# A change to a kernel

A Trainium2 kernel in raw Bass. Each change is traced through the code before it is run; then its result is given, and at the end why.

## The inputs

From the reference program:

~~~python
D_MODEL = 2048
BATCH = 1
SEQ = 256
DEPTH = 1
DEC_BATCH = 1
DEC_SEQ = 32
PAST_LEN = 128
CHUNK = 64
N_META = 16
D_RNN = 2560
N_RNN_BLOCKS = 16
RNN_BLOCK = D_RNN // N_RNN_BLOCKS
CONV_W = 4
LRU_C = 8.0
N_HEADS_M = 8
DV_M = D_MODEL // N_HEADS_M
DQK_M = DV_M // 2
HQK = N_HEADS_M * DQK_M
HV = N_HEADS_M * DV_M
N_GROUPS = 4
EXPERTS_PER_GROUP = 4
N_EXPERTS = N_GROUPS * EXPERTS_PER_GROUP
TOP_K_IN_GROUP = 2
D_EXPERT = 512
IN_SIZES = (D_RNN, D_RNN, HQK, HQK, HV, HV, 2 * N_HEADS_M, D_MODEL, D_MODEL)
N_IN = 2 * D_RNN + 2 * HQK + 2 * HV + 2 * N_HEADS_M + 2 * D_MODEL
EPS = 1e-6
kernel_name = "hawk_mlstm_hmoe_streaming_step"
F32 = jnp.float32
~~~

The reference program's inputs, by name, type and shape:

~~~text
x_prompt: float32 [1, 256, 2048]
x_sample: float32 [1, 32, 2048]
state_rglru_conv: float32 [1, 1, 3, 2560]
state_rglru_h: float32 [1, 1, 2560]
state_mlstm_C: float32 [1, 1, 8, 128, 256]
state_mlstm_n: float32 [1, 1, 8, 128]
state_mlstm_m: float32 [1, 1, 8]
meta_tokens: float32 [16, 2048]
norm1_w: float32 [1, 2048]
w_in: float32 [1, 2048, 15376]
b_gates: float32 [1, 16]
conv_w: float32 [1, 4, 2560]
conv_b: float32 [1, 2560]
rg_a_w: float32 [1, 16, 160, 160]
rg_a_b: float32 [1, 2560]
rg_x_w: float32 [1, 16, 160, 160]
rg_x_b: float32 [1, 2560]
rg_lambda: float32 [1, 2560]
mlstm_norm_w: float32 [1, 2048]
w_proj_rnn: float32 [1, 2560, 2048]
w_proj_mlstm: float32 [1, 2048, 2048]
w_out: float32 [1, 2048, 2048]
norm2_w: float32 [1, 2048]
w_router_group: float32 [1, 2048, 4]
b_router_group: float32 [1, 4]
w_router_expert: float32 [1, 2048, 16]
b_router_expert: float32 [1, 16]
w_exp_gate: float32 [1, 16, 2048, 512]
w_exp_up: float32 [1, 16, 2048, 512]
w_exp_down: float32 [1, 16, 512, 2048]
norm_f_w: float32 [2048]
~~~

## The kernel

This version passes the check below. Parts that the changes do not touch are left out, as marked.

~~~python
def build(nc, A, O):
    import concourse.bass as bass
    from concourse import mybir
    from contextlib import ExitStack
    F32, I32, F32R = mybir.dt.float32, mybir.dt.int32, mybir.dt.float32r
    ACT, ALU, AX = mybir.ActivationFunctionType, mybir.AluOpType, mybir.AxisListType
    P = 128
    NM, DM = A["meta_tokens"].shape
    NP, NS = A["x_prompt"].shape[1], A["x_sample"].shape[1]
    TP = NM + NP
    T = TP + NS
    DR = A["conv_w"].shape[2]
    CW = A["conv_w"].shape[1]
    NB, RB = A["rg_a_w"].shape[1], A["rg_a_w"].shape[2]
    NH, DQK, DV = A["state_mlstm_C"].shape[2:]
    NG, NE = A["w_router_group"].shape[2], A["w_router_expert"].shape[2]
    EG = NE // NG
    DE = A["w_exp_gate"].shape[3]
    EPS = 1e-6
    KD = DM // P
    KR = DR // P
    KE = DE // P
# ... lines 23 to 28 left out
    PADDED = T + 2 * (CW - 1)
# ... lines 30 to 37 left out
    CAP = P // 2
    NPAIR = NE // 2
    MAXR = -(-T // CAP)
# ... lines 41 to 53 left out
    with ctx:
        place = {}
        def sb(name, shape, dt=F32):
            place[name] = (nc.sbuf_base + 31) // 32 * 32
            return ctx.enter_context(nc.sbuf_tensor(name, shape, dt))
        def rounded(name, host, at, words):
            return nc.alloc_sbuf_tensor_at(name, [P, words], F32R, offset=place[host] + 4 * at)[:, :]
        def sem(name):
            return ctx.enter_context(nc.semaphore(name))
        def bcast(row):
            return row.partition_broadcast(P)
        UW = KD * 2 * P
        ring = sb("ring", [P, 4, UW])
        XNT = sb("XNT", [P, KD, T])
        OG = sb("OG", [P, KD, T])
        BW = 2 * T + 3 * DV
        HB = sb("HB", [P, NH, BW])
        XG = sb("XG", [P, 2 * KR, PADDED])
        ident = sb("ident", [P, P])
        ones = sb("ones", [P, P])
        before = sb("before", [P, P])
# ... lines 75 to 90 left out
        HALF = 3 * DM
# ... lines 92 to 107 left out
        DW = T + TP - P - NS + NL
        dw, hh, sq = ml(DW), ml(2 * T), ml(2 * T)
# ... lines 110 to 113 left out
        FREE_EARLY = (at[0] - 3 * DV) // T
        at[0] = rows0
        li, lf, bc, gg, wp, ws, t0, t1 = (ml(T)[0:NH] for _ in range(8))
# ... lines 117 to 123 stand in the diff
        bank = [ctx.enter_context(nc.psum_tensor(f"bank{i}", [P, 512], F32)) for i in range(8)]
        V_N1, V_N2, V_MN, V_CB = 0, KD, 2 * KD, 3 * KD
        V_AB, V_XB, V_LM = V_CB + KR, V_CB + 2 * KR, V_CB + 3 * KR
        V_CW, V_H0, V_CS = P, P + CW * KR, 2 * P
        SC = [(P, 0, TP, 0), (P, TP, TP - P, P), (NL, TP + TP - P, NL, 2 * P)]
        slot_full = [sem(f"slot_full{b}") for b in range(4)]
        groups_done, dve_evac, act_evac = sem("groups_done"), sem("dve_evac"), sem("act_evac")
        dve_steps, act_steps = sem("dve_steps"), sem("act_steps")
        n0b = sq[:, 0:P]
        diag8 = sb("diag8", [NH, 2 * NH])[:, :]
        zeros_i = sb("zeros_i", [P, (SLOTS + P) // P], I32)
# ... lines 135 to 137 left out
        xs = rounded("xs", "HB", DM, 2 * DM).rearrange("p (k e c) -> p k e c", k=KD, e=2)
        ysb = HBf[:, 3 * DM:5 * DM].rearrange("p (e n) -> p e n", e=2)
        def half(slot, c):
            return slot[:, c * HW:(c + 1) * HW].rearrange("p (k n) -> p k n", k=KE)
        HW = UW // 2
        w_raw = [ring[:, b, :] for b in range(4)]
        w_low = [rounded(f"w_low{b}", "ring", b * UW, UW) for b in range(4)]
        XKf = XGf[:, HALF:2 * HALF]
        w_high = [rounded(f"w_high{c}", "XNT" if c < 2 else "XG", (0 if c < 2 else HALF) + c % 2 * HW, HW)
                  .rearrange("p (k n) -> p k n", k=KE) for c in range(4)]
        HC = KE * CAP
# ... lines 149 to 156 stand in the diff
        hb_rounded = rounded("hb_rounded", "HB", 0, NH * BW).rearrange("p (h n) -> p h n", h=NH)
        xg_rounded = rounded("xg_rounded", "XG", 0, 2 * KR * PADDED).rearrange("p (k t) -> p k t", k=2 * KR)
        yr_high = rounded("yr_high", "XG", 0, KR * T).rearrange("p (k t) -> p k t", k=KR)
        ym_high = rounded("ym_high", "XG", KR * PADDED, KD * T).rearrange("p (k t) -> p k t", k=KD)
        out_t = XGf[:, HALF:HALF + KD * T].rearrange("p (k t) -> p k t", k=KD)
        CWORDS = KD * P
        ringf = ring[:, :, :].rearrange("p a b -> p (a b)")
        raw = [ringf[:, b * CWORDS:(b + 1) * CWORDS].rearrange("p (k n) -> p k n", k=KD) for b in range(4)]
        low_ = [rounded(f"low{b}", "ring", b * CWORDS, CWORDS) for b in range(4)]
        high_ = [rounded(f"high{b}", "ring", (4 + b) * CWORDS, CWORDS) for b in range(4)]
# ... lines 167 to 186 left out
        cmx = rt(2, 1)[:, 0, :]
# ... lines 188 to 205 left out
        N_OUT = N_PM + KD
        G_MOE = N_OUT + KD
        T_MG = N_PR + KD
        T_PM, T_OUT = T_MG + KD, T_MG + 2 * KD
        LOADS_MOE = [G_MOE // 4] * 4
# ... lines 211 to 215 left out
            if h_ + 3 < NH:
                ORDER += [("v", 2 * h_ + 6), ("v", 2 * h_ + 7)]
# ... lines 218 to 223 stand in the diff
        for t_ in range(T_OUT + KD):
            on_dve = KIND[t_] == "v" if t_ < N_PR else not T_MG <= t_ < T_PM
# ... lines 226 to 228 left out
        rounds_ready = sem("rounds_ready")
# ... lines 230 to 263 left out
        logits = sem("logits")
        chosen = sem("chosen")
# ... lines 266 to 272 stand in the diff
        t_rest = sem("t_rest")
        yr_split = sem("yr_split")
# ... lines 275 to 279 left out
        w_split = sem("w_split")
# ... lines 281 to 288 left out
        w_rest = sem("w_rest")
        halves_used = sem("halves_used")
# ... lines 291 to 297 stand in the diff
        ss_init = sem("ss_init")
        ss_done = sem("ss_done")
# ... lines 300 to 326 left out
        silu_done = sem("silu_done")
# ... lines 328 to 344 left out
        def wait_apart(eng, reached, counter, value):
            value = eng.to_reg(value)
            eng.wait_ge(reached, 1)
            eng.wait_ge(counter, value)
# ... lines 349 to 351 left out
            def step(self, ins, beside=None):
                ins.then_inc(self.counter, 1)
                self.n += 1
                if beside is None:
                    self.eng.wait_ge(self.counter, self.base + self.n)
                else:
                    wait_apart(self.eng, beside, self.counter, self.base + self.n)
# ... lines 359 to 366 left out
        def _(sp):
# ... lines 368 to 370 left out
            for name, k in (("norm1_w", KD), ("norm2_w", KD), ("mlstm_norm_w", KD), ("conv_b", KR),
                            ("rg_a_b", KR), ("rg_x_b", KR), ("rg_lambda", KR)):
                sp.dma_start(vstage[r:r + k, 0, :], rows_of(name, k)).then_inc(vec_loaded, 16)
                r += k
            sp.dma_start(vstage[0:CW * KR, 1, :], A["conv_w"][0].rearrange("w (k f) -> (w k) f", k=KR)).then_inc(vec_loaded, 16)
            sp.dma_start(vstage[CW * KR:VB_ROWS, 1, :], A["state_rglru_h"][0].rearrange("a (k f) -> (a k) f", k=KR)).then_inc(vec_loaded, 16)
            sp.dma_start(vstage[0:VC_ROWS, 2, :], A["state_rglru_conv"][0, 0].rearrange("w (k f) -> (w k) f", k=KR)).then_inc(vec_loaded, 16)
            def load_params():
                sp.dma_start(wgif[:, :, :], w_in[:, :, C_GIF:C_GIF + 2 * NH]).then_inc(par_loaded, 16)
                sp.dma_start(wrt[:, :, 0:NG], A["w_router_group"][0].rearrange("(p k) n -> p k n", p=P)).then_inc(par_loaded, 16)
                sp.dma_start(wrt[:, :, NG:NG + NE], A["w_router_expert"][0].rearrange("(p k) n -> p k n", p=P)).then_inc(par_loaded, 16)
                sp.dma_start(gates8[:, 2:4], A["b_gates"][0].rearrange("(c h) -> h c", h=NH), allow_slow_non_contiguous=True).then_inc(par_loaded, 16)
                sp.dma_start(gates8[:, 0:1], A["state_mlstm_m"][0].rearrange("a h -> h a"), allow_slow_non_contiguous=True).then_inc(par_loaded, 16)
                sp.dma_start(nst[:, 2 * NH:3 * NH], A["state_mlstm_n"][0, 0].rearrange("h k -> k h"), allow_slow_non_contiguous=True).then_inc(par_loaded, 16)
# ... lines 385 to 398 left out
            sp.wait_ge(x_loaded, 16 * 5)
            for n in range(G_MOE):
                if n >= 4:
                    sp.wait_ge(groups_done, n - 3)
                dst = ringf[:, n % 4 * CWORDS:(n % 4 + 1) * CWORDS]
                short = N_PR <= n < N_MG and (n - N_PR) % 5 == 4
                sp.dma_start(dst.rearrange("p (k n) -> p k n", k=KR - KD if short else KD), chunk(n)).then_inc(slot_full[n % 4], 16)
                if n == 3:
                    load_params()
            def expert_unit(e, k):
                if k < 4:
                    w, h = (w_eg if k < 2 else w_eu), KD // 2
                    return w[:, e, (k % 2) * h:(k % 2 + 1) * h, :].rearrange("p e k n -> p (e k) n")
                return w_ed[:, e, (k - 4) * (KE // 2):(k - 3) * (KE // 2), :].rearrange("p e k n -> p (e k) n")
            def unit_view(b, k):
                return ring[:, b, :].rearrange("p (k n) -> p k n", k=(KD // 2 if k < 4 else KE // 2))
            for b in (0, 2, 1, 3):
                sp.wait_ge(groups_done, G_MOE - 2 if b % 2 == 0 else G_MOE)
                if b == 2:
# ... lines 418 to 439 stand in the diff
                if t >= 4:
                    on_dve, count = EVAC[t - 4]
                    pe.wait_ge(dve_evac if on_dve else act_evac, count)
            def product(n, t, rhs_high, rhs_low, ready=None):
                pe.wait_ge(t_rest, n + 1)
                bank_free(t)
                hi, lo, dst = high[n % 4], low[n % 4], bank[t % 4][:, 0:T]
                for k in range(KD):
                    if ready is not None:
                        pe.wait_ge(ready, k + 1)
                    pe.matmul(dst, hi[:, k, :], rhs_high(k), start=(k == 0), stop=False)
                    pe.matmul(dst, hi[:, k, :], rhs_low(k), start=False, stop=False)
                    last = pe.matmul(dst, lo[:, k, :], rhs_high(k), start=False, stop=(k == KD - 1))
                last.then_inc(groups_done, 1)
# ... lines 454 to 478 left out
            last.then_inc(groups_done, 1)
# ... lines 480 to 530 left out
            def states(h):
                pe.wait_ge(kp_ready, h + 1)
                for c in range(2):
                    dst = bank[6][:, 0:DV] if c == 0 else bank[7][:, 0:1]
# ... lines 535 to 537 left out
                    dst = bank[6][:, DV:2 * DV] if c == 0 else bank[7][:, 1:2]
# ... lines 539 to 575 left out
            for g in range(KD // 4):
# ... lines 577 to 591 left out
                for j in range(4):
# ... lines 593 to 598 left out
                    last.then_inc(pr_done if j < 3 else groups_done, 1)
# ... lines 600 to 641 left out
                    pe.matmul(bank[5][0:n, i * NE:(i + 1) * NE], (before if j == i else ones)[0:m, 0:n],
                              picked[0:m, j, :], start=(j == 0), stop=(j == i))
            for j, (_, m) in enumerate(TT):
# ... lines 645 to 653 stand in the diff
                    for c in range(4):
# ... lines 655 to 710 stand in the diff
            def load_x(done):
                split = [(0, NM, P - NM), (P - NM, 0, P), (2 * P - NM, 0, PL)]
# ... lines 713 to 726 left out
            def split(n):
                act.wait_ge(slot_full[n % 4], (n // 4 + 1) * 16)
                act.activation(high[n % 4], raw[n % 4], ACT.Copy).then_inc(t_split, 1)
# ... lines 730 to 736 left out
            def evac(t):
                kind, k = KIND[t], INDEX[t]
                act.wait_ge(groups_done, t + 1)
                src = bank[t % 4]
                if kind == "xr":
                    act.activation(XG[:, k, CW - 1:CW - 1 + TP], src[:, 0:TP], ACT.Copy)
                    act.activation(XG[:, k, S0 + CW - 1:PADDED], src[:, TP:T], ACT.Copy).then_inc(act_evac, 1)
                elif kind == "gr":
                    act.activation(XG[:, KR + k, 0:T], src[:, 0:T], ACT.Copy).then_inc(act_evac, 1)
                elif kind == "q":
                    act.activation(HB[:, k, 0:T], src[:, 0:T], ACT.Copy).then_inc(act_evac, 1)
                elif kind == "k":
                    act.activation(HB[:, k, T:2 * T], src[:, 0:T], ACT.Copy, scale=float(DQK) ** -0.5).then_inc(act_evac, 1)
                elif kind == "v":
# ... lines 751 to 753 left out
                    act.activation(vT[u % 2], src[:, 0:T], ACT.Copy).then_inc(vt_ready, 1)
# ... lines 755 to 856 left out
            def evac_mg(i):
                act.wait_ge(groups_done, N_MG + i + 1)
                act.activation(XGf[:, i * T:(i + 1) * T], bank[(T_MG + i) % 4][:, 0:T], ACT.Sigmoid).then_inc(act_evac, 1)
            for n in range(N_MG, N_PM):
# ... lines 861 to 863 left out
                else:
                    act.wait_ge(groups_done, N_MG)
                k = n - N_MG
                act.activation(ym_high[:, k, :], HB[:, k // 2, (k % 2) * T:(k % 2 + 1) * T], ACT.Copy).then_inc(ym_split, 1)
            def split_mixed(i):
                act.wait_ge(dve_evac, EVAC[T_PM + i][1])
                act.activation(x_high[:, i, :], HB[:, i // 2, (2 + i % 2) * T:(3 + i % 2) * T], ACT.Copy).then_inc(mix_split, 1)
            for n in range(N_PM, N_OUT):
# ... lines 872 to 874 left out
                if n == N_PM + 1:
                    act.wait_ge(groups_done, N_PM)
# ... lines 877 to 882 left out
            for n in range(N_OUT, G_MOE):
                if n + 2 < G_MOE:
# ... lines 885 to 889 left out
            act.wait_ge(groups_done, G_MOE)
            for i, (t, n) in enumerate(TT):
                act.wait_ge(x2_ready, (i + 1) * (KD // 4))
                act.activation(junk2[0:n], xtok[0:n, i, :], ACT.Square, accum_out=small[0:n, 9 + i:10 + i]).then_inc(ss2_done, 1)
                act.wait_ge(ss2_done, i + 1)
            act.wait_ge(var2, 1)
            act.activation(small[:, 12:15], small[:, 12:15], ACT.Sqrt).then_inc(std2, 1)
# ... lines 897 to 943 stand in the diff
            act.wait_ge(fin_var, 1)
            act.activation(small[:, 21:24], small[:, 21:24], ACT.Sqrt).then_inc(fin_std, 1)
        @block.vector
        def _(v):
            own = Steps(v, dve_steps)
            step = own.step
            def log1p(e, s, s2, p):
                step(v.tensor_scalar(s, e, 2.0, None, ALU.add))
# ... lines 952 to 959 left out
            def root_mean(a, b, n_, ready, rooted):
                v.tensor_scalar(small[:, b:b + 3], small[:, a:a + 3], 1.0 / n_, EPS, ALU.mult, ALU.add).then_inc(ready, 1)
                v.wait_ge(rooted, 1)
            v.sem_inc(cn_ready, 1)
# ... lines 964 to 971 left out
            v.wait_ge(slot_full[0], 16)
            step(v.tensor_copy(high[0], raw[0]))
            v.tensor_tensor(low[0], raw[0], high[0].bitcast(F32), ALU.subtract).then_inc(t_rest, 1)
# ... lines 975 to 979 left out
            def rest(n):
                v.wait_ge(t_split, n)
                v.tensor_tensor(low[n % 4], raw[n % 4], high[n % 4].bitcast(F32), ALU.subtract).then_inc(t_rest, 1)
            rest(1)
            for k in range(KD):
                v.wait_ge(xn_split, k + 1)
                v.scalar_tensor_tensor(out=x_low[:, k, :], in0=bank[1 + k % 7][:, 0:T], scalar=vec[:, V_N1 + k:V_N1 + k + 1],
                                       in1=x_high[:, k, :].bitcast(F32), op0=ALU.mult, op1=ALU.subtract).then_inc(xnt_ready, 1)
# ... lines 988 to 1077 left out
            def values_in(t):
                v.wait_ge(vt_done, V_SEQ[t] + 1)
                h, c = INDEX[t] // 2, INDEX[t] % 2
                dst = HB[:, h, HV0:HV0 + 3 * DV].rearrange("p (a n) -> p a n", a=3)[:, :, c * P:(c + 1) * P]
# ... lines 1082 to 1226 left out
            def merge(i):
# ... lines 1228 to 1231 left out
                v.tensor_tensor(r_, r_, m, ALU.add).then_inc(dve_evac, 1)
            def rest_of_mixed(i):
                v.wait_ge(mix_split, i + 1)
                c = slice((2 + i % 2) * T, (3 + i % 2) * T)
                v.tensor_tensor(hb_rounded[:, i // 2, c], HB[:, i // 2, c], x_high[:, i, :].bitcast(F32),
                                ALU.subtract).then_inc(mix_rest, 1)
# ... lines 1238 to 1243 left out
            def block_out(i):
                v.wait_ge(groups_done, N_OUT + i + 1)
# ... lines 1246 to 1257 left out
            for i, (t, n) in enumerate(TT):
                for q in range(KD // 4):
# ... lines 1260 to 1262 left out
                    v.tensor_tensor(xtok[0:n, i, c], xtok[0:n, i, c], bank[u % 4][0:n, :], ALU.add).then_inc(x2_ready, 1)
# ... lines 1264 to 1274 left out
                v.wait_ge(xn2_t, k + 1)
                v.tensor_copy(xn2t[:, k, :], bank[k % 4][:, 0:T]).then_inc(xn2t_ready, 1)
# ... lines 1277 to 1282 stand in the diff
                v.tensor_tensor(gl[0:n, i, :], bank[4][0:n, i * R:i * R + NG], brt[0:n, 0:NG], ALU.add)
                last = v.tensor_tensor(el[0:n, i, :], bank[4][0:n, i * R + NG:(i + 1) * R], brt[0:n, NG:R], ALU.add)
# ... lines 1285 to 1303 left out
            v.tensor_tensor(ex, v2, v1, ALU.subtract).then_inc(cols_e, 1)
# ... lines 1305 to 1310 left out
            v.tensor_tensor(picked, E1, E2, ALU.add).then_inc(chosen, 1)
# ... lines 1312 to 1321 left out
            step(v.tensor_tensor(sl, rk, kc[:, 0:NE].rearrange("p (a j) -> p a j", a=1).broadcast_to([P, 3, NE]), ALU.add))
            for m in range(1, MAXR):
                step(v.tensor_scalar(slt, rk, float(m * CAP), float(ROUND_ROWS - CAP), ALU.is_ge, ALU.mult))
                step(v.tensor_tensor(sl, sl, slt, ALU.add))
            for c, E_ in enumerate((E1, E2)):
                step(v.tensor_tensor(slt, E_, sl, ALU.mult))
                step(v.tensor_reduce(slf[:, :, c:c + 1], slt, AX.X, ALU.add))
            step(v.tensor_copy(slot_i[:, :, :], slf.rearrange("p a c -> p c a")))
            step(v.tensor_reduce(cmx[:, 0:1], bank[6][:, 0:NE], AX.X, ALU.max))
            step(v.memset(cmx[:, 1:2], 1.0))
# ... lines 1332 to 1381 stand in the diff
                                            in1=xtok[0:n, i, :], op0=ALU.mult, op1=ALU.add))
                v.scalar_tensor_tensor(out=xtok[0:n, i, :], in0=y2[0:n, i, :], scalar=w2[0:n, i, :],
                                       in1=xtok[0:n, i, :], op0=ALU.mult, op1=ALU.add).then_inc(fin_ss, 1)
# ... lines 1385 to 1391 left out
        def _(pool):
# ... lines 1393 to 1432 left out
            with pool.Fori(0, NH) as h:
                pool.wait_ge(cn_ready, h + 1)
                pool.dma_start(c0, C0[bass.ds(h, 1), :, :].rearrange("a k v -> (a k) v")).then_inc(c0_loaded, 16)
                wait_apart(pool, gt_ready, cn_ready, h + 2)
                pool.dma_start(O["p_C"][0, 0][bass.ds(h, 1), :, :].rearrange("a k v -> (a k) v"), cn[:, 0:DV]).then_inc(cn_stored, 16)
                pool.dma_start(O["s_C"][0, 0][bass.ds(h, 1), :, :].rearrange("a k v -> (a k) v"), cn[:, DV:2 * DV]).then_inc(cn_stored, 16)
# ... lines 1439 to 1450 left out
            pool.wait_ge(rounds_ready, 1)
            pool.tensor_tensor(add2[:, :], ident[:, 0:CAP], ident[:, CAP:P], ALU.add).then_inc(add2_ready, 1)
            for c in range(2):
                for i, (t, n) in enumerate(TT):
                    pool.indirect_dma_start(out=slot_token[:, :], out_offset=bass.IndirectOffsetOnAxis(ap=slot_i[0:n, c, i:i + 1], axis=0),
# ... lines 1456 to 1462 stand in the diff
                    pool.dma_start(slot_out[bass.ds(k * P + ROUND_ROWS, P), :], HBf[:, 2 * DM:3 * DM]).then_inc(rest_zeroed, 16)
                pool.wait_ge(rest_zeroed, (SLOTS - ROUND_ROWS) // P * 16)
            with pool.Else():
                pool.nop()
            def gather(p, p1):
                pool.dma_start(gidx[:, :], slot_token[bass.ds(p * P, P), :]).then_inc(idx_loaded, 16)
                wait_apart(pool, rounds_ready, idx_loaded, p1 * 16)
# ... lines 1470 to 1487 stand in the diff
                    for c, dst in enumerate((y1, y2)):
                        pool.indirect_dma_start(out=dst[0:n, i, :], out_offset=None, in_=table,
                                                in_offset=bass.IndirectOffsetOnAxis(ap=slot_i[0:n, c, i:i + 1], axis=0)).then_inc(y_loaded[i], 16)
            with pool.If(nr > 1):
# ... lines 1492 to 1500 left out
def kernel(**inputs):
# ... lines 1502 to 1507 left out
    for name, value in inputs.items():
        a = np.ascontiguousarray(value)
        arrays["in_" + name] = a
        A[name] = nc.dram_tensor("in_" + name, a.shape, mybir.dt.from_np(a.dtype), kind="ExternalInput").ap()
# ... lines 1512 to 1522 left out
~~~

## The check

Each version is built for the chip and then run in the instruction-level simulator with its race detector on. The run must end, and the outputs must be finite and agree with the reference within bounds. A version can fail by a data race, a semaphore race, a deadlock, NaN or inf, wrong values, a read of memory that it has not written, or a refusal by the build. The simulator fills memory that was never written with NaN and refuses most reads of bytes that still belong to an earlier tile.

## Change 1, to the kernel above

~~~diff
--- before.py
+++ after.py
@@ -117,7 +117,7 @@
         small2 = sb("small2", [P, NS])
         kc = sb("kc", [P, NE + EG])
         tokid = sb("tokid", [P, 3], I32)
-        nrounds = sb("nrounds", [P, 1], I32)
+        nrounds = sb("nrounds", [P, 2], I32)
         slot_i = sb("slot_i", [P, 2, 3], I32)
         gidx = sb("gidx", [P, 1], I32)
         RTW = sb("RTW", [P, 6])
@@ -149,8 +149,6 @@
         gu = XKf[:, UW:UW + 2 * DE].rearrange("p (a n) -> p a n", a=2)
         sg = XKf[:, UW + 2 * DE:UW + 2 * DE + HC]
         hf = XKf[:, UW + 2 * DE + HC:UW + 2 * DE + 2 * HC]
-        hs_high = rounded("hs_high", "XG", HALF + UW + 2 * DE + 2 * HC, HC)
-        hs_low = rounded("hs_low", "XG", HALF + UW + 2 * DE + 3 * HC, HC)
         add2 = tri[:, 0:CAP]
         x_high = rounded("x_high", "XNT", 0, KD * T).rearrange("p (k t) -> p k t", k=KD)
         x_low = rounded("x_low", "OG", 0, KD * T).rearrange("p (k t) -> p k t", k=KD)
@@ -218,6 +216,9 @@
         ORDER += [("mgr", 2 * NH - 2), ("mgr", 2 * NH - 1)]
         assert len(ORDER) == N_PR
         KIND, INDEX = [o[0] for o in ORDER], [o[1] for o in ORDER]
+        def first(m, c):
+            return c
+        BEFORE = {2: 0, 3: 1, 4: 2, 5: 3, 6: 4, 7: 5, 8: 8, 9: 9, 10: 10, 11: 11}
         FIRST = {"xr": 0, "gr": DR, "q": C_Q, "k": C_Q + NH * DQK, "v": C_V, "og": C_OG, "mgr": C_MG}
         V_SEQ = {t_: sum(1 for u_ in range(t_) if KIND[u_] == "v") for t_ in range(N_PR) if KIND[t_] == "v"}
         EVAC, counts = [], [0, 0]
@@ -266,7 +267,7 @@
         rank_mm = sem("rank_mm")
         rows_gathered = sem("rows_gathered")
         rows_t_done = sem("rows_t_done")
-        xgt_ready = sem("xgt_ready")
+        xs_ready = [sem(f"xs_ready{e}") for e in range(2)]
         h_act = sem("h_act")
         xn_split = sem("xn_split")
         t_split = sem("t_split")
@@ -291,7 +292,6 @@
         gu_copied = sem("gu_copied")
         gu_summed = sem("gu_summed")
         xs_high = sem("xs_high")
-        h_steps = sem("h_steps")
         y_out = sem("y_out")
         y_free = sem("y_free")
         x_loaded = sem("x_loaded")
@@ -418,22 +418,35 @@
                     sp.wait_ge(t_split, G_MOE - 2)
                 sp.dma_start(unit_view(b, b), expert_unit(slice(0, 1), b)).then_inc(slot_full[b], 16)
             sp.wait_ge(rounds_ready, 1)
-            n = sp.value_load(nrounds[0:1, 0:1], min_val=1, max_val=MAXR)
-            def pair(q, turn):
-                for u in range(4, 12):
-                    sp.wait_ge(groups_done, turn * 12 + (G_MOE + u - 3))
-                    sp.dma_start(unit_view(u % 4, u % 6), expert_unit(bass.ds(q * 2 + u // 6, 1), u % 6)
-                                 ).then_inc(slot_full[u % 4], 16)
-            with sp.Fori(0, n * NPAIR - 1) as t:
-                pair(t % NPAIR, t)
-                for b in range(4):
-                    sp.wait_ge(groups_done, t * 12 + (G_MOE + 8 + b + 1))
-                    sp.dma_start(unit_view(b, b), expert_unit(bass.ds(((t + 1) % NPAIR) * 2, 1), b)).then_inc(slot_full[b], 16)
-            pair(NPAIR - 1, n * NPAIR - 1)
-            sp.wait_ge(groups_done, n * (NPAIR * 12) + (G_MOE - 12 + 8 + 1))
-            sp.dma_start(unit_view(0, 0), expert_unit(slice(0, 1), 0)).then_inc(slot_full[0], 16)
+            n = sp.value_load(nrounds[0:1, 1:2], min_val=1, max_val=MAXR)
+            tail = sp.value_load(nrounds[0:1, 0:1], min_val=NPAIR - 1, max_val=MAXR * NPAIR - 1)
+            def unit(t, j, e, k):
+                sp.wait_ge(groups_done, t * 12 + (G_MOE + j - 1))
+                b = (2 + j) % 4
+                sp.dma_start(unit_view(b, k), expert_unit(e, k)).then_inc(slot_full[b], 16)
+            def pair(q, turn, after):
+                first, second = bass.ds(q * 2, 1), bass.ds(q * 2 + 1, 1)
+                unit(turn, 2, second, 0)
+                unit(turn, 3, second, 1)
+                unit(turn, 4, first, 4)
+                unit(turn, 5, first, 5)
+                unit(turn, 6, second, 2)
+                unit(turn, 7, second, 3)
+                if after is None:
+                    unit(turn, 8, second, 4)
+                    unit(turn, 9, second, 5)
+                else:
+                    unit(turn, 8, after, 0)
+                    unit(turn, 9, after, 1)
+                    unit(turn, 10, second, 4)
+                    unit(turn, 11, second, 5)
+                    unit(turn, 12, after, 2)
+                    unit(turn, 13, after, 3)
+            with sp.Fori(0, tail) as t:
+                pair(t % NPAIR, t, bass.ds(((t + 1) % NPAIR) * 2, 1))
+            pair(NPAIR - 1, tail, None)
             for b in range(4):
-                wait_apart(sp, rounds_ready, slot_full[b], n * (NPAIR * 3 * 16) + (LOADS_MOE[b] + (1 if b == 0 else 0)) * 16)
+                wait_apart(sp, rounds_ready, slot_full[b], n * (NPAIR * 3 * 16) + LOADS_MOE[b] * 16)
         @block.tensor
         def _(pe):
             def bank_free(t):
@@ -645,9 +658,9 @@
                 last = pe.matmul(bank[6][:, 0:NE], ones[0:m, :], picked[0:m, j, :], start=(j == 0), stop=(j == 2))
             last.then_inc(rank_mm, 1)
             pe.wait_ge(add2_ready, 1)
-            pe.sem_inc(halves_used, 2)
             pe.wait_ge(rounds_ready, 1)
-            nr = pe.value_load(nrounds[0:1, 0:1], min_val=1, max_val=MAXR)
+            nr = pe.value_load(nrounds[0:1, 1:2], min_val=1, max_val=MAXR)
+            tail = pe.value_load(nrounds[0:1, 0:1], min_val=NPAIR - 1, max_val=MAXR * NPAIR - 1)
             def gather_transpose(p1):
                 pe.wait_ge(rows_gathered, p1 * 16)
                 for b in range(4):
@@ -655,56 +668,71 @@
                         k = 4 * b + c
                         last = pe.transpose(bank[b][:, c * P:(c + 1) * P], rows[:, k * P:(k + 1) * P], ident[:, :])
                 last.then_inc(rows_t_done, 1)
+            def gate_up(p, s, q, e, u):
+                dst = bank[4 + u // 2][:, 0:DE]
+                for f in range(2):
+                    pe.wait_ge(w_rest, p(16, 2 * q + f + 1))
+                    w_hi, w_lo = w_high[(2 * q + f) % 4], half(w_low[s % 4], f)
+                    for k in range(KE):
+                        kk = ((u % 2) * 2 + f) * KE + k
+                        pe.matmul(dst, xs[:, kk, e, :], w_hi[:, k, :], start=(kk == 0), stop=False)
+                        last = pe.matmul(dst, xs[:, kk, e, :], w_lo[:, k, :], start=False, stop=(kk == KD - 1))
+                    if f == 0:
+                        last.then_inc(halves_used, 1)
+                last.then_inc(groups_done, 1)
+            def add_halves(p, e):
+                pe.wait_ge(h_act, p(2, e + 1))
+                pe.wait_ge(gu_copied, p(4, 2 * e + 2))
+                for c in range(2):
+                    for j in range(KE):
+                        last = pe.matmul(bank[6][:, (c * KE + j) * CAP:(c * KE + j + 1) * CAP],
+                                         gu[:, c, j * P:(j + 1) * P], add2[:, :], start=True, stop=True)
+                last.then_inc(gu_summed, 1)
+            def down(p, s, e):
+                pe.wait_ge(h_act, p(2, e + 2))
+                for u in range(2):
+                    pe.wait_ge(slot_full[(s + u) % 4], p(48, ((s + u) // 4 + LOADS_MOE[0] + 1) * 16))
+                    for c in range(2):
+                        k = 2 * u + c
+                        w = half(w_raw[(s + u) % 4], c)
+                        for b in range(4):
+                            last = pe.matmul(bank[b][0:CAP, 0:DE], hf[:, k * CAP:(k + 1) * CAP], w[:, b, :],
+                                             start=(k == 0), stop=(k == KE - 1))
+                    last.then_inc(groups_done, 1)
+            def pair(p, more):
+                gate_up(p, 2, 2, 0, 2)
+                gate_up(p, 3, 3, 0, 3)
+                pe.wait_ge(gu_copied, p(4, 1))
+                gate_up(p, 4, 4, 1, 0)
+                add_halves(p, 0)
+                gate_up(p, 5, 5, 1, 1)
+                pe.wait_ge(y_out, p(2, 1))
+                down(p, 6, 0)
+                gate_up(p, 8, 6, 1, 2)
+                if more:
+                    pe.wait_ge(y_out, p(2, 2))
+                    gather_transpose(p(1, 2))
+                gate_up(p, 9, 7, 1, 3)
+                if more:
+                    pe.wait_ge(gu_copied, p(4, 3))
+                    pe.wait_ge(xs_ready[0], p(1, 2))
+                    gate_up(p, 10, 8, 0, 0)
+                add_halves(p, 1)
+                if more:
+                    gate_up(p, 11, 9, 0, 1)
+                    pe.wait_ge(xs_ready[1], p(1, 2))
+                    down(p, 12, 1)
+                else:
+                    pe.wait_ge(y_out, p(2, 2))
+                    down(p, 10, 1)
             gather_transpose(1)
-            with pe.Fori(0, nr * NPAIR) as p:
-                for e in range(2):
-                    if e == 0:
-                        pe.wait_ge(xgt_ready, p + 1)
-                    for u in range(4):
-                        ru, c = 6 * e + u, u // 2
-                        if u % 2 == 0:
-                            pe.wait_ge(gu_copied, p * 4 + (2 * e + c + 1))
-                        for f in range(2):
-                            pe.wait_ge(w_rest, p * 24 + (2 * ru + f + 1))
-                            w_hi, w_lo = w_high[(2 * ru + f) % 4], half(w_low[ru % 4], f)
-                            for k in range(KE):
-                                kk = ((u % 2) * 2 + f) * KE + k
-                                lhs = xs[:, kk, e, :]
-                                pe.matmul(bank[4 + c][:, 0:DE], lhs, w_hi[:, k, :], start=(kk == 0), stop=False)
-                                last = pe.matmul(bank[4 + c][:, 0:DE], lhs, w_lo[:, k, :], start=False, stop=(kk == KD - 1))
-                            if f == 0:
-                                last.then_inc(halves_used, 1)
-                        last.then_inc(groups_done, 1)
-                    if e == 1:
-                        pe.wait_ge(y_out, p * 2 + 2)
-                        gather_transpose(p + 2)
-                    pe.wait_ge(h_act, p * 2 + (e + 1))
-                    for c in range(2):
-                        pe.wait_ge(gu_copied, p * 4 + (2 * e + c + 3))
-                        for j in range(KE):
-                            last = pe.matmul(bank[6][:, (c * KE + j) * CAP:(c * KE + j + 1) * CAP],
-                                             gu[:, c, j * P:(j + 1) * P], add2[:, :], start=True, stop=True)
-                    last.then_inc(gu_summed, 1)
-                    pe.wait_ge(h_act, p * 2 + (e + 2))
-                    if e == 0:
-                        pe.wait_ge(y_out, p * 2 + 1)
-                    else:
-                        pe.wait_ge(xgt_ready, p + 2)
-                    for u in range(2):
-                        ru = 6 * e + 4 + u
-                        for c in range(2):
-                            pe.wait_ge(w_rest, p * 24 + (2 * ru + c + 1))
-                            w_hi, w_lo = w_high[(2 * ru + c) % 4], half(w_low[ru % 4], c)
-                            k = 2 * u + c
-                            hh, hl = hs_high[:, k * CAP:(k + 1) * CAP], hs_low[:, k * CAP:(k + 1) * CAP]
-                            for b in range(4):
-                                dst = bank[b][0:CAP, 0:DE]
-                                pe.matmul(dst, hh, w_hi[:, b, :], start=(k == 0), stop=False)
-                                pe.matmul(dst, hl, w_hi[:, b, :], start=False, stop=False)
-                                last = pe.matmul(dst, hh, w_lo[:, b, :], start=False, stop=(k == KE - 1))
-                            if c == 0:
-                                last.then_inc(halves_used, 1)
-                        last.then_inc(groups_done, 1)
+            pe.wait_ge(xs_ready[0], 1)
+            pe.wait_ge(xs_ready[1], 1)
+            gate_up(first, 0, 0, 0, 0)
+            gate_up(first, 1, 1, 0, 1)
+            with pe.Fori(0, tail) as p:
+                pair(lambda m, c: p * m + c, True)
+            pair(lambda m, c: tail * m + c, False)
         @block.scalar
         def _(act):
             own = Steps(act, act_steps)
@@ -897,47 +925,70 @@
             act.wait_ge(cols_e, 1)
             act.activation(gkey, gkey, ACT.Exp)
             act.activation(ex, ex, ACT.Exp).then_inc(exps_e, 1)
-            act.sem_inc(gu_copied, 2)
+            def split_half(p, s, q, c):
+                if c == 0:
+                    act.wait_ge(slot_full[s % 4], p(48, (s // 4 + LOADS_MOE[0] + 1) * 16))
+                    if q >= 2:
+                        act.wait_ge(halves_used, p(8, q - 1))
+                elif q >= 2:
+                    act.wait_ge(groups_done, p(12, G_MOE + BEFORE[q] + 1))
+                act.activation(w_high[(2 * q + c) % 4], half(w_raw[s % 4], c), ACT.Copy).then_inc(w_split, 1)
+            def split_unit(p, s, q):
+                split_half(p, s, q, 0)
+                split_half(p, s, q, 1)
+            split_unit(first, 0, 0)
             act.wait_ge(rounds_ready, 1)
             act.wait_ge(xn2_stored, 16 * 3)
-            nr = act.value_load(nrounds[0:1, 0:1], min_val=1, max_val=MAXR)
-            def split_weights(p, ru):
-                b = ru % 4
-                act.wait_ge(slot_full[b], (p * 3 + (ru // 4 + LOADS_MOE[b] + 1)) * 16)
-                for c in range(2):
-                    if c == 0:
-                        act.wait_ge(halves_used, p * 12 + (ru + 1))
-                    else:
-                        act.wait_ge(groups_done, p * 12 + (G_MOE + ru - 1))
-                    act.activation(w_high[(2 * ru + c) % 4], half(w_raw[b], c), ACT.Copy).then_inc(w_split, 1)
-            def split_rows(p1):
+            nr = act.value_load(nrounds[0:1, 1:2], min_val=1, max_val=MAXR)
+            tail = act.value_load(nrounds[0:1, 0:1], min_val=NPAIR - 1, max_val=MAXR * NPAIR - 1)
+            def split_rows(p1, e):
                 act.wait_ge(rows_t_done, p1)
+                if e == 1:
+                    act.wait_ge(xs_ready[0], p1)
                 for b in range(4):
-                    act.activation(xs[:, 4 * b:4 * b + 4, :, 0:CAP],
-                                   bank[b][:, :].rearrange("p (k e c) -> p k e c", k=4, e=2), ACT.Copy).then_inc(xs_high, 1)
-            def copy_gu(p, e, c):
-                act.wait_ge(groups_done, p * 12 + (G_MOE + 6 * e + 2 * c + 2))
-                if c == 0:
-                    act.wait_ge(gu_summed, p * 2 + (e + 1))
+                    act.activation(xs[:, 4 * b:4 * b + 4, e, 0:CAP],
+                                   bank[b][:, :].rearrange("p (k e c) -> p k e c", k=4, e=2)[:, :, e, :], ACT.Copy).then_inc(xs_high, 1)
+            def copy_gu(p, s, e, c):
+                act.wait_ge(groups_done, p(12, G_MOE + s + 1))
                 act.activation(gu[:, c, :].rearrange("p (k q) -> p q k", k=KE),
                                bank[4 + c][:, 0:DE].rearrange("p (q k) -> p q k", k=KE), ACT.Copy).then_inc(gu_copied, 1)
-            act.sem_inc(gu_summed, 1)
-            split_weights(0, 0)
-            split_rows(1)
-            with act.Fori(0, nr * NPAIR) as p:
-                for e in range(2):
-                    for u in range(1, 4):
-                        split_weights(p, 6 * e + u)
-                    copy_gu(p, e, 0)
-                    split_weights(p, 6 * e + 4)
-                    copy_gu(p, e, 1)
-                    act.wait_ge(gu_summed, p * 2 + (e + 2))
-                    act.wait_ge(h_act, p * 2 + (e + 1))
-                    act.activation(sg, bank[6][:, 0:HC], ACT.Silu).then_inc(silu_done, 1)
-                    if e == 1:
-                        split_rows(p + 2)
-                    split_weights(p, 6 * e + 5)
-                    split_weights(p, 6 * e + 6)
+            def silu_of(p, e):
+                act.wait_ge(gu_summed, p(2, e + 1))
+                act.activation(sg, bank[6][:, 0:HC], ACT.Silu).then_inc(silu_done, 1)
+            def pair(p, more):
+                split_unit(p, 4, 4)
+                split_half(p, 5, 5, 0)
+                copy_gu(p, 3, 0, 1)
+                split_half(p, 5, 5, 1)
+                split_half(p, 8, 6, 0)
+                split_half(p, 8, 6, 1)
+                silu_of(p, 0)
+                split_half(p, 9, 7, 0)
+                copy_gu(p, 5, 1, 0)
+                split_half(p, 9, 7, 1)
+                if more:
+                    split_half(p, 10, 8, 0)
+                    split_rows(p(1, 2), 0)
+                    split_half(p, 10, 8, 1)
+                    split_half(p, 11, 9, 0)
+                copy_gu(p, 9, 1, 1)
+                if more:
+                    split_half(p, 11, 9, 1)
+                    split_rows(p(1, 2), 1)
+                silu_of(p, 1)
+                if more:
+                    split_unit(p, 14, 10)
+                    copy_gu(p, 11, 0, 0)
+                    split_unit(p, 15, 11)
+            split_unit(first, 1, 1)
+            split_rows(1, 0)
+            split_rows(1, 1)
+            split_unit(first, 2, 2)
+            copy_gu(first, 1, 0, 0)
+            split_unit(first, 3, 3)
+            with act.Fori(0, tail) as p:
+                pair(lambda m, c: p * m + c, True)
+            pair(lambda m, c: tail * m + c, False)
             for i, (t, n) in enumerate(TT):
                 act.wait_ge(fin_ss, i + 1)
                 act.activation(y1[0:n, i, :], xtok[0:n, i, :], ACT.Square, accum_out=small[0:n, 18 + i:19 + i]).then_inc(fin_sq, 1)
@@ -1277,6 +1328,9 @@
             v.memset(gl, 0.0)
             v.memset(el, 0.0)
             step(v.memset(rk, 0.0))
+            for c in range(2):
+                v.wait_ge(w_split, c + 1)
+                v.tensor_tensor(half(w_low[0], c), half(w_raw[0], c), w_high[c].bitcast(F32), ALU.subtract).then_inc(w_rest, 1)
             v.wait_ge(logits, 1)
             R = NG + NE
             for i, (t, n) in enumerate(TT):
@@ -1332,50 +1386,66 @@
             for m in range(1, MAXR):
                 step(v.scalar_tensor_tensor(out=cmx[:, 1:2], in0=cmx[:, 0:1], scalar=float(m * CAP), in1=cmx[:, 1:2],
                                             op0=ALU.is_gt, op1=ALU.add))
-            v.tensor_copy(nrounds[:, :], cmx[:, 1:2]).then_inc(rounds_ready, 1)
+            step(v.tensor_scalar(cmx[:, 0:1], cmx[:, 1:2], float(NPAIR), -1.0, ALU.mult, ALU.add))
+            v.tensor_copy(nrounds[:, :], cmx[:, 0:2]).then_inc(rounds_ready, 1)
             v.sem_inc(h_act, 1)
             v.sem_inc(y_out, 1)
             v.wait_ge(rounds_ready, 1)
-            nr = v.value_load(nrounds[0:1, 0:1], min_val=1, max_val=MAXR)
-            def rest_of_weights(p, ru):
-                for c in range(2):
-                    v.wait_ge(w_split, p * 24 + (2 * ru + c + 1))
-                    v.tensor_tensor(half(w_low[ru % 4], c), half(w_raw[ru % 4], c),
-                                    w_high[(2 * ru + c) % 4].bitcast(F32), ALU.subtract).then_inc(w_rest, 1)
-            def rest_of_rows(p):
+            nr = v.value_load(nrounds[0:1, 1:2], min_val=1, max_val=MAXR)
+            tail = v.value_load(nrounds[0:1, 0:1], min_val=NPAIR - 1, max_val=MAXR * NPAIR - 1)
+            def rest_half(p, s, q, c):
+                v.wait_ge(w_split, p(16, 2 * q + c + 1))
+                v.tensor_tensor(half(w_low[s % 4], c), half(w_raw[s % 4], c),
+                                w_high[(2 * q + c) % 4].bitcast(F32), ALU.subtract).then_inc(w_rest, 1)
+            def rest_unit(p, s, q):
+                rest_half(p, s, q, 0)
+                rest_half(p, s, q, 1)
+            def rest_of_rows(p, made, e):
                 for b in range(4):
-                    v.wait_ge(xs_high, p * 4 + (b + 1))
-                    last = v.tensor_tensor(xs[:, 4 * b:4 * b + 4, :, CAP:2 * CAP],
-                                           bank[b][:, :].rearrange("p (k e c) -> p k e c", k=4, e=2),
-                                           xs[:, 4 * b:4 * b + 4, :, 0:CAP].bitcast(F32), ALU.subtract)
-                last.then_inc(xgt_ready, 1)
-            rest_of_weights(0, 0)
-            for b in range(4):
-                v.wait_ge(xs_high, b + 1)
-                last = v.tensor_tensor(xs[:, 4 * b:4 * b + 4, :, CAP:2 * CAP],
-                                       bank[b][:, :].rearrange("p (k e c) -> p k e c", k=4, e=2),
-                                       xs[:, 4 * b:4 * b + 4, :, 0:CAP].bitcast(F32), ALU.subtract)
-            last.then_inc(xgt_ready, 1)
-            with v.Fori(0, nr * NPAIR) as p:
-                for e in range(2):
-                    for u in range(1, 5):
-                        rest_of_weights(p, 6 * e + u)
-                    v.wait_ge(silu_done, p * 2 + (e + 1))
-                    v.tensor_tensor(hf, sg, bank[6][:, HC:2 * HC], ALU.mult).then_inc(h_steps, 1)
-                    v.wait_ge(h_steps, p * 4 + (2 * e + 1))
-                    v.tensor_copy(hs_high, hf).then_inc(h_steps, 1)
-                    v.wait_ge(h_steps, p * 4 + (2 * e + 2))
-                    v.tensor_tensor(hs_low, hf, hs_high.bitcast(F32), ALU.subtract).then_inc(h_act, 1)
-                    if e == 1:
-                        rest_of_rows(p + 1)
-                    rest_of_weights(p, 6 * e + 5)
-                    rest_of_weights(p, 6 * e + 6)
-                    v.wait_ge(groups_done, p * 12 + (G_MOE + 6 * e + 6))
-                    if e == 0:
-                        v.wait_ge(y_free, p + 1)
-                    for b in range(4):
-                        last = v.tensor_copy(ysb[0:CAP, e, b * DE:(b + 1) * DE], bank[b][0:CAP, 0:DE])
-                    last.then_inc(y_out, 1)
+                    v.wait_ge(xs_high, p(8, made + 4 * e + b + 1))
+                    last = v.tensor_tensor(xs[:, 4 * b:4 * b + 4, e, CAP:2 * CAP],
+                                           bank[b][:, :].rearrange("p (k e c) -> p k e c", k=4, e=2)[:, :, e, :],
+                                           xs[:, 4 * b:4 * b + 4, e, 0:CAP].bitcast(F32), ALU.subtract)
+                last.then_inc(xs_ready[e], 1)
+            def hidden(p, e):
+                v.wait_ge(silu_done, p(2, e + 1))
+                v.tensor_tensor(hf, sg, bank[6][:, HC:2 * HC], ALU.mult).then_inc(h_act, 1)
+            def results_out(p, s, e):
+                v.wait_ge(groups_done, p(12, G_MOE + s + 1))
+                if e == 0:
+                    v.wait_ge(y_free, p(1, 1))
+                for b in range(4):
+                    last = v.tensor_copy(ysb[0:CAP, e, b * DE:(b + 1) * DE], bank[b][0:CAP, 0:DE])
+                last.then_inc(y_out, 1)
+            def pair(p, more):
+                rest_unit(p, 4, 4)
+                rest_unit(p, 5, 5)
+                rest_half(p, 8, 6, 0)
+                hidden(p, 0)
+                rest_half(p, 8, 6, 1)
+                rest_unit(p, 9, 7)
+                results_out(p, 7, 0)
+                if more:
+                    rest_half(p, 10, 8, 0)
+                    rest_of_rows(p, 8, 0)
+                    rest_half(p, 10, 8, 1)
+                    rest_unit(p, 11, 9)
+                    rest_of_rows(p, 8, 1)
+                hidden(p, 1)
+                if more:
+                    rest_unit(p, 14, 10)
+                    rest_unit(p, 15, 11)
+                    results_out(p, 13, 1)
+                else:
+                    results_out(p, 11, 1)
+            rest_unit(first, 1, 1)
+            rest_of_rows(first, 0, 0)
+            rest_of_rows(first, 0, 1)
+            rest_unit(first, 2, 2)
+            rest_unit(first, 3, 3)
+            with v.Fori(0, tail) as p:
+                pair(lambda m, c: p * m + c, True)
+            pair(lambda m, c: tail * m + c, False)
             for i, (t, n) in enumerate(TT):
                 v.wait_ge(y_loaded[i], 16 * 2)
                 step(v.scalar_tensor_tensor(out=xtok[0:n, i, :], in0=y1[0:n, i, :], scalar=w1[0:n, i, :],
@@ -1456,7 +1526,8 @@
                                             in_=tokid[0:n, i:i + 1], in_offset=None).then_inc(perm_written, 16)
             pool.wait_ge(perm_written, 16 * 6)
             pool.wait_ge(xn2_stored, 16 * 3)
-            nr = pool.value_load(nrounds[0:1, 0:1], min_val=1, max_val=MAXR)
+            nr = pool.value_load(nrounds[0:1, 1:2], min_val=1, max_val=MAXR)
+            tail = pool.value_load(nrounds[0:1, 0:1], min_val=NPAIR - 1, max_val=MAXR * NPAIR - 1)
             with pool.If(nr > 1):
                 step(pool.memset(HBf[:, 2 * DM:3 * DM], 0.0))
                 with pool.Fori(0, (SLOTS - ROUND_ROWS) // P) as k:
@@ -1470,18 +1541,22 @@
                 pool.indirect_dma_start(out=rows, out_offset=None, in_=xn2_rows[:, :],
                                         in_offset=bass.IndirectOffsetOnAxis(ap=gidx[:, :], axis=0)).then_inc(rows_gathered, 16)
             pool.sem_inc(y_free, 1)
-            gather(0, 1)
-            with pool.Fori(0, nr * NPAIR) as p:
-                pool.wait_ge(rows_gathered, (p + 1) * 16)
-                pool.wait_ge(rows_t_done, p + 1)
-                gather(p + 1, p + 2)
+            def store(p, more):
+                if more:
+                    pool.wait_ge(rows_gathered, (p + 1) * 16)
+                    pool.wait_ge(rows_t_done, p + 1)
+                    gather(p + 1, p + 2)
                 pool.wait_ge(y_out, p * 2 + 3)
                 pool.dma_start(slot_out[bass.ds(p * P, P), :].rearrange("(e s) n -> s e n", e=2), ysb[0:CAP]).then_inc(y_stored, 16)
                 pool.wait_ge(y_stored, (p + 1) * 16)
                 pool.sem_inc(y_free, 1)
+            gather(0, 1)
+            with pool.Fori(0, tail) as p:
+                store(p, True)
+            store(tail, False)
             wait_apart(pool, rounds_ready, y_stored, nr * (NPAIR * 16))
-            wait_apart(pool, rounds_ready, rows_gathered, nr * (NPAIR * 16) + 16)
-            wait_apart(pool, rounds_ready, xgt_ready, nr * NPAIR + 1)
+            wait_apart(pool, rounds_ready, rows_gathered, nr * (NPAIR * 16))
+            wait_apart(pool, rounds_ready, xs_ready[1], nr * NPAIR)
             wait_apart(pool, rounds_ready, groups_done, nr * (NPAIR * 12) + G_MOE)
             def results(table):
                 for i, (t, n) in enumerate(TT):
~~~

### Trace

1. The diff, in order.
   - `nrounds` grows to `[P, 2]`, adding one int32 per partition.
   - `hs_high` and `hs_low` go.
   - `first` and `BEFORE` are added.
   - `xgt_ready` becomes the list `xs_ready`, and `h_steps` goes.
   - sp: two value loads, and weight units are reordered through `unit`/`pair`, touching `groups_done`, `slot_full` and the four ring slots.
   - PE: `gate_up`, `add_halves`, `down` and `pair`, with banks 0-3 for rows and down, 4-5 for gate/up, 6 for sums.
   - act: `split_half`, an early `split_unit(first, 0, 0)`, `split_rows` per expert, `copy_gu` and `silu_of`.
   - vector: an early `w_low[0]` subtraction before `logits`, a two-column `nrounds`, then `pair`.
   - pool: `store`, with final counts changed by one gather.

2. The `nrounds` columns. `cmx[:, 1:2]` holds the round count. `step(v.tensor_scalar(cmx[:, 0:1], cmx[:, 1:2], float(NPAIR), -1.0, ...))` puts 8n-1 in column 0, and the copy takes `cmx[:, 0:2]`. The readers use `[0:1, 1:2]` for n and `[0:1, 0:1]` for `tail`, bounded 7 to 39 (T = 304, CAP = 64, MAXR = 5). Both columns are written before `rounds_ready`, and the `step` wait orders the first write before the copy. This agrees.

3. Ring order on sp. `unit(t, j, ...)` fills position s = j + 2 in slot (2 + j) % 4 after `G_MOE + 12t + j - 1` groups.
   - First trip: j = 2 fills s = 4, slot 0, after group s = 0. j = 4 fills s = 6, slot 2, after groups 0 to 2. j = 13 fills s = 15, slot 3, after groups through 11. Each wait covers the previous user of its slot.
   - Trip 3: j = 2 waits `G_MOE + 37`, so group 36, which is the previous trip's s = 12 in slot 0, is done.
   - Last trip: `after is None` gives s = 4 to 11 only.
   - Total loads are 4 + 12·tail + 8 = 12·8n, or 3 per slot per pair, which is the closing wait `n * (NPAIR * 3 * 16) + LOADS_MOE[b] * 16`.

4. PE order against these positions. Outside the loop, s = 0 and 1. A trip does 2, 3, 4, 5, down 6 and 7, gate_up 8, 9, 10, 11, down 12 and 13. That is twelve `groups_done` in the same order as the loads. For `down(p, 12, 1)` the wait is `12 // 4 + LOADS_MOE[0] + 1`, the fourth load of slot 0, and j = 10 supplies it. The last `down(p, 10, 1)` waits for the third load of slot 2, supplied by j = 8 in the `None` branch. The counts fit.

5. Are the new down operands legal? `hf` and `w_raw` are both F32, as the printed `gu` with `add2` pairing is, and the output is 512 fp32 words, one bank. `hf` is written by `hidden`, and its `h_act` increment is awaited by `pe.wait_ge(h_act, p(2, e + 2))`. No second-half bytes are read under the deleted names in the printed lines.

6. `w_high` reuse. Buffer (2q + c) % 4 was last used by q - 2. Half 0 waits `halves_used` at `p(8, q - 1)`: for q = 4 that is 3, so units q = 0, 1, 2 have finished their first halves. Half 1 waits on `BEFORE[q]`: for q = 4 that is 2, requiring group s = 2, the position of q = 2. For q = 8 it is s = 8, the position of q = 6. These hold.

7. Now the early act split. Old code reached `split_weights(0, 0)` after `rounds_ready`. New code calls `split_unit(first, 0, 0)` before it, straight after
   `act.wait_ge(cols_e, 1)`, `act.activation(gkey, gkey, ACT.Exp)`, `act.activation(ex, ex, ACT.Exp).then_inc(exps_e, 1)`.
   It waits `slot_full[0]` for the first expert load, which sp issues after `groups_done` reaches `G_MOE - 2`. It writes XNT words 0 to 4095. Whether a router buffer shares XNT lies in left-out lines and cannot be decided here. Its two `then_inc(w_split, 1)` are the first two increments of `w_split` that the printed code makes.

8. The vector counterpart. After `step(v.memset(rk, 0.0))` the new lines are
   `for c in range(2):`
   `v.wait_ge(w_split, c + 1)`
   followed by the subtraction into `w_low[0]`, and only then the existing `v.wait_ge(logits, 1)`. So vector stands at `w_split >= 1` before it reads any router logit.

9. Who satisfies that wait? Only act's `split_half(first, 0, 0, 0)` makes the first increment. Is act free to reach it? Act's stream must first pass `act.wait_ge(cols_e, 1)`. Its increment is printed on vector: `v.tensor_tensor(ex, v2, v1, ALU.subtract).then_inc(cols_e, 1)`, standing after `wait_ge(logits, 1)`, after the `gl`/`el` additions, and so after the new `w_split` waits. Values at the stop: `w_split` = 0 with vector waiting for 1, and `cols_e` = 0 with act waiting for 1. Each waits for an instruction later in the other's stream.

10. Could either engine slip past? ScalarE and VectorE queues are strict FIFO, according to the PSUM page of the Trainium skill, so neither can run an instruction behind its blocked wait. Could a left-out line raise `cols_e` earlier? The increment shown rides on the subtraction that makes `ex`, and act's `Exp` of `ex` follows the wait for 1; an earlier increment would let that `Exp` run on an unfinished `ex`. Could an earlier `w_split` exist? The former `v.wait_ge(w_split, p * 24 + (2 * ru + c + 1))` counted from 1 at the first MoE half, so the base is zero. The cycle closes on every schedule.

11. Consequences elsewhere. PE goes on to `logits` and then to work needing `chosen`, which vector never sends. Sp, pool and PE stop at `rounds_ready` or before. No loop of the new MoE section is entered.

12. The remaining places, briefly. On pool the loop gathers p + 1 only for p < tail, so gathers total 8n, matching `nr * (NPAIR * 16)`, and `xs_ready[1]` totals 8n as well. On vector `rest_half` for q = 10 waits `16p + 21`, and act emits halves in the same order 4, 5, 6, 7, 8, 9, 10, 11. `rest_of_rows(p, 8, 0)` waits `8p + 9`, the first increment after the prologue's eight. None of these faults before the stop in step 9.

13. Weighing. The pipeline arithmetic agrees wherever it was followed. Sharing of XNT with hidden buffers stays open, but the act write to it is never reached. The certain fault is the circular wait between vector's `w_split` and act's `cols_e`, met at the router before the MoE loops. The forecast is that the run stops there without ending, a deadlock.

Verdict before the run: it deadlocks (chance of passing: 3 in 100).

### Result

The version deadlocked.

~~~text
DeadlockException: Deadlock detected!
simulate(): machine quiescent with 57 timeline(s) still parked — deadlock:
  core 0 I-10108: parked on SemWait { wait: SyncWait { sync_type: semaphore, id: 147, ant_name: Some("chosen"), wait_mode: sem_ge_imm, wait_value: Some(1), wait_reg: None }, receive_overhead_ns: 29 }
  core 0 I-11782: parked on SemWait { wait: SyncWait { sync_type: semaphore, id: 207, ant_name: Some("cols_e"), wait_mode: sem_ge_imm, wait_value: Some(1), wait_reg: None }, receive_overhead_ns: 8 }
[cut]
~~~

## Trying a fix

Steps 8 to 10 found this fault. I-11782's `cols_e` at 1 is act's wait, and I-10108's `chosen` at 1 is likely PE's; both increments stand on vector behind its early `w_split` wait. Moving that loop past `chosen` breaks the cycle and leaves act's XNT write ordered after the router's reads.

~~~diff
--- before.py
+++ after.py
@@ -1329,7 +1329,4 @@
             v.memset(el, 0.0)
             step(v.memset(rk, 0.0))
-            for c in range(2):
-                v.wait_ge(w_split, c + 1)
-                v.tensor_tensor(half(w_low[0], c), half(w_raw[0], c), w_high[c].bitcast(F32), ALU.subtract).then_inc(w_rest, 1)
             v.wait_ge(logits, 1)
             R = NG + NE
@@ -1364,4 +1361,7 @@
             step(last)
             v.tensor_tensor(picked, E1, E2, ALU.add).then_inc(chosen, 1)
+            for c in range(2):
+                v.wait_ge(w_split, c + 1)
+                v.tensor_tensor(half(w_low[0], c), half(w_raw[0], c), w_high[c].bitcast(F32), ALU.subtract).then_inc(w_rest, 1)
             v.wait_ge(exps_e, 1)
             step(v.tensor_reduce(gw, gkey, AX.X, ALU.add))
~~~

Vector now raises `cols_e` and `chosen` before it waits for `w_split`. Act's first split needs `cols_e` and the first expert load, neither of which waits for vector's moved lines. The first two `w_rest` increments keep their order and count. The risks are a left-out router buffer sharing XNT words 0 to 4095, and a fault in the new MoE loops that the stop hid. The printed counts there agree, so a pass is more likely than not. Chance of passing: 72 in 100.

The patched version passed the check.

The pass confirms that moving vector's loop behind `chosen` cures the circular wait; the patched version was not run on a chip. Given up is the subtraction's place before `logits`; act's early split stays. "ordered after the router's reads" was a guess at left-out lines: the printed `cols_e` wait orders act's XNT write only behind vector's work up to that increment and behind what that work had waited for, the `logits` increment included.

## Why change 1 failed

The rule comes from the code: two in-order streams that each wait for an increment standing later in the other, which nothing else makes, both stop for good. Before the change, all expert weight splits and their subtractions came after `rounds_ready`, when act had already passed its `cols_e` wait and vector no longer owed it a router result. The queues are strict FIFO on silicon too, by the page that step 10 names, so a chip would hang too (not run).

The trace in hindsight. The forecast was right, and by the real cause. Steps 8 and 9 decided it. The parked `chosen` wait, whose engine the message does not name, agrees with step 11's "PE goes on to `logits` and then to work needing `chosen`". Step 10's claim that no left-out line raises `cols_e` earlier was inference; the parked wait settles it. Step 7's doubt about XNT lay in left-out lines; the patched version keeps act's early write where the change put it, and the check found no fault there. The MoE loops of steps 3 to 6 and 12, never entered in the failing run, are unchanged in the patched version, which passed.

To carry over. When work that begins with a wait is hoisted on one engine, check that the increment it needs stands, on the other engine, ahead of every wait that the first engine satisfies only later.
